# A change to a kernel

A Trainium2 kernel in raw Bass. Each change is traced through the code before it is run; then its result is given, and at the end why.

## The inputs

From the reference program:

~~~python
D_MODEL = 1024
BATCH = 1
SEQ = 1024
DEPTH = 1
DEC_BATCH = 1
DEC_SEQ = 32
PAST_LEN = 256
CHUNK = 64
MEM_LEN = 256
HG_HEADS = 4
HG_DIM = 128
HG_WIDTH = HG_HEADS * HG_DIM
FX_HEADS = 8
FX_DIM = 64
FX_WIDTH = FX_HEADS * FX_DIM
MIX_WIDTH = HG_WIDTH + FX_WIDTH
IN_COLS = 4 * HG_WIDTH + 3 * FX_WIDTH + FX_HEADS
Q_BLOCK = 128
XA_HEADS = 4
XA_DIM = D_MODEL // XA_HEADS
N_GROUPS = 4
EXPERTS_PER_GROUP = 8
N_EXPERTS = N_GROUPS * EXPERTS_PER_GROUP
TOP_K = 2
D_EXPERT = 512
ROW_BLOCK = 128
LN_EPS = 1e-5
RMS_EPS = 1e-6
DN_ALPHA = (2 * DEPTH) ** 0.25
DN_BETA = (8 * DEPTH) ** -0.25
kernel_name = 'hymba_style_hgrn2_fox_hmoe_stream_step'
F32 = jnp.float32
~~~

The reference program's inputs, by name, type and shape:

~~~text
x_prompt: float32 [1, 1024, 1024]
x_sample: float32 [1, 32, 1024]
cache_fox_k: float32 [1, 1, 256, 8, 64]
cache_fox_v: float32 [1, 1, 256, 8, 64]
cache_fox_logf: float32 [1, 1, 256, 8]
state_hgrn: float32 [1, 1, 4, 128, 128]
cache_mem_k: float32 [1, 1, 256, 4, 256]
cache_mem_v: float32 [1, 1, 256, 4, 256]
mem_prompt: float32 [1, 256, 1024]
w_in: float32 [1, 1024, 3592]
fox_fbias: float32 [1, 8]
hgrn_lb: float32 [2, 512]
hgrn_norm_g: float32 [1, 512]
w_out: float32 [1, 1024, 1024]
ln1_g: float32 [1, 1024]
ln1_b: float32 [1, 1024]
xa_wq: float32 [1, 1024, 1024]
xa_wk: float32 [1, 1024, 1024]
xa_wv: float32 [1, 1024, 1024]
xa_wo: float32 [1, 1024, 1024]
ln2_g: float32 [1, 1024]
ln2_b: float32 [1, 1024]
moe_w_group: float32 [1, 1024, 4]
moe_b_group: float32 [1, 4]
moe_w_expert: float32 [1, 1024, 32]
moe_b_expert: float32 [1, 32]
moe_w_gate: float32 [1, 32, 1024, 512]
moe_w_up: float32 [1, 32, 1024, 512]
moe_w_down: float32 [1, 32, 512, 1024]
ln3_g: float32 [1, 1024]
ln3_b: float32 [1, 1024]
~~~

## The kernel

This version passes the check below. Parts that the changes do not touch are left out, as marked.

~~~python
import numpy as np
import concourse.bass as bass
from concourse import mybir
from contextlib import ExitStack
F32 = mybir.dt.float32
I32 = mybir.dt.int32
U32 = mybir.dt.uint32
ALU = mybir.AluOpType
ACT = mybir.ActivationFunctionType
AX = mybir.AxisListType
P = 128
D = 1024
KD = D // P
SEQ, DEC = 1024, 32
T = SEQ + DEC
NT = (T + P - 1) // P
PAST, MEM = 256, 256
HH, HD = 4, 128
FH, FD = 8, 64
XH, XD = 4, 256
G, EG = 4, 8
NE = G * EG
DE = 512
KE = DE // P
NOVER = (2 * T) // P
NB = NE + NOVER
ALPHA = 2.0 ** 0.25
LN_EPS, RMS_EPS = 1e-5, 1e-6
BANK = 512
BIG = 1.0e30
KX = FD + 2
CLAMP = 80.0
CHUNKS = ((0, 512), (512, 512), (1024, DEC))
C_HG, C_FX = HH * HD, FH * FD
def rows_of(t):
    return P if t < NT - 1 else DEC
def cols_of(t):
    return slice(t * P, t * P + rows_of(t))
def build(nc, io):
    ctx = ExitStack()
    with ctx:
        def sem(name):
            return ctx.enter_context(nc.semaphore(name))
        NCONST = 1920
        consts = ctx.enter_context(nc.sbuf_tensor("consts", [P, NCONST], F32))
        cpos = [0]
        def const(n):
            a = cpos[0]
            cpos[0] += n
            assert cpos[0] <= NCONST, cpos[0]
            return consts[:, a:a + n]
# ... lines 52 to 55 left out
        before = const(P)
# ... lines 57 to 73 left out
        lnv = const(2)
        rstd = const(2)
# ... lines 76 to 79 left out
        tables = const(2 * NB)
        tok_tab, gate_tab = tables[:, 0:NB], tables[:, NB:2 * NB]
        tok_idx = const(NB).bitcast(U32)
        dest_i = const(2 * NT).bitcast(U32).rearrange("p (k t) -> p k t", t=NT)
        over_f = const(NOVER + 1)
        over_i = const(NOVER + 1).bitcast(I32)
        gate2 = const(2)
        eps_ln = const(1)
        eps_rms = const(1)
        one_col = const(1)
        ARENA = 51200
        arena = ctx.enter_context(nc.sbuf_tensor("arena", [P, ARENA], F32))
        XT, W, MIX = 0, KD * T, KD * T + 8192
        R = MIX + KD * T
        def at(a, n):
            assert a + n <= ARENA, (a, n)
            return arena[:, a:a + n]
        def view(_at, names, **n):
            size = 1
            for v in n.values():
                size *= v
            return at(_at, size).rearrange(f"p ({names}) -> p {names}", **n)
# ... lines 102 to 133 left out
        Q_IN, K_IN, Q_ALL, MIDDLE, K_END = range(5)
# ... lines 135 to 150 left out
        EXP = [0, 12288]
        wg = [view(a, "k n", k=KD, n=DE) for a in EXP]
        wu = [view(a + 4096, "k n", k=KD, n=DE) for a in EXP]
        wd = [view(a + 8192, "k n", k=KE, n=D) for a in EXP]
        xe = view(R + 9216, "a n", a=2, n=D)
        xeT = view(R + 11264, "a b t", a=2, b=8, t=P)
        hh = view(R + 13312, "a n", a=2, n=DE)
        hhT = view(R + 14336, "a b t", a=2, b=KE, t=P)
        ye = view(R + 15360, "a n", a=2, n=D)
        sg = at(R + 17408, DE)
        ln3_par = view(R + 17920, "i n", i=2, n=D)
        rt = [R + 23552]
        def route(names, **n):
            size = 1
            for v in n.values():
                size *= v
            rt[0] += size
            return view(rt[0] - size, names, **n)
# ... lines 169 to 180 left out
        overs = route("i e", i=4, e=NE)
        over3 = route("j e", j=NOVER, e=NE)
        pick = route("a t", a=2, t=P)
        place = route("a n", a=2, n=2 * NB)
# ... lines 185 to 187 left out
        psum = ctx.enter_context(nc.psum_tensor("psum", [P, 8 * BANK], F32))
        x2_dram = nc.dram_tensor("x2_rows", [T, D], F32, kind="Internal").ap()
        y_dram = nc.dram_tensor("y_blocks", [NB * P, D], F32, kind="Internal").ap()
# ... lines 191 to 225 left out
        top_ready = sem("top_ready")
        wg_in, wu_in, wd_in = ([sem(f"{n}_in{i}") for i in range(2)] for n in ("wg", "wu", "wd"))
        xe_in = [sem(f"xe_in{i}") for i in range(2)]
        y_out = [sem(f"y_out{i}") for i in range(2)]
        gu_done, xt_done, ht_done, y_done = (sem(n) for n in ("gu_done", "xt_done", "ht_done", "y_done"))
        g_exp, xt_ready, h_ready, hT_ready, y_ready = (sem(n) for n in ("g_exp", "xt_ready", "h_ready", "hT_ready", "y_ready"))
        gate_ready = sem("gate_ready")
        o_w, o_x, o_step, o_y = (sem(n) for n in ("o_w", "o_x", "o_step", "o_y"))
        o_gate = sem("o_gate")
        g_in = [sem(f"g_in{i}") for i in range(2)]
        sum_ready = sem("sum_ready")
        fin_ready = sem("fin_ready")
        jobs, bank_last, taken = {}, {}, {"act": 0, "dve": 0}
        def free_banks(pe, key, banks, consumer):
            need = {}
            for b in banks:
                if b in bank_last:
                    _, _, c, n = jobs[bank_last[b]]
                    need[c] = max(need.get(c, 0), n + 1)
            for c, n in need.items():
                pe.wait_ge(evac[c], n)
            if consumer is not None:
                enter_job(key, banks, consumer)
            return psum[:, banks[0] * BANK:(banks[-1] + 1) * BANK]
        def enter_job(key, banks, consumer):
            assert key not in jobs
            jobs[key] = (len(jobs) + 1, banks, consumer, taken[consumer])
            taken[consumer] += 1
            for b in banks:
                bank_last[b] = key
        def filled(eng, key):
            n, banks, _, _ = jobs[key]
            eng.wait_ge(pe_done, n)
            return psum[:, banks[0] * BANK:(banks[-1] + 1) * BANK]
        def emptied(eng, key):
            _, _, c, n = jobs[key]
            eng.wait_ge(evac[c], n + 1)
        used = {"act": 0, "dve": 0}
        def take(ins, key):
            _, _, c, n = jobs[key]
            assert used[c] == n, (key, used[c], n)
            used[c] += 1
            ins.then_inc(evac[c], 1)
        def chain_of(eng, s):
            n = [0]
            def link(ins):
                n[0] += 1
                ins.then_inc(s, 1)
                eng.wait_ge(s, n[0])
            return link
        w_in = io["w_in"][0]
        w_p = w_in.rearrange("(p k) n -> p k n", k=KD)
        off = {n: i * 512 for i, n in enumerate(("zq", "zf", "zi", "zg", "fq", "fk", "fv", "ff"))}
        def halves(w):
            v = w.rearrange("(k p) n -> p k n", p=P)
            return v[:, 0:4, :], v[:, 4:8, :]
        def colhalf(w, s):
            return w.rearrange("(p k) n -> p k n", k=KD)[:, :, s * 512:(s + 1) * 512]
        W_ORDER = ["fk", "fq", "fv", "zf", "zq", "zg", "zi", "wo1", "wo0", "wk0", "wk1", "wv0", "wv1",
                   "wq0", "wq1", "xo1", "xo0"]
        W_LAST = {"fk": ("FK", NT - 1), "fq": ("FQ", 3), "fv": ("FV", NT - 1), "zf": ("ZF", 3), "zq": ("ZQ", 3),
# ... lines 287 to 289 left out
        def slot_of(name):
            return W_ORDER.index(name) % 2
        def weights(eng, name):
            n = W_ORDER.index(name)
            eng.wait_ge(w_loaded[n % 2], 16 * (n // 2 + 1))
            return wslot[n % 2]
        assert slot_of("wo0") == 0 and slot_of("xo0") == 0
        FOX = [(i, h) for i in range(NT) for h in range(FH)]
        def key_blocks(i, h):
            if i < NT - 1:
                return [(ka[0:KX, h, j * P:(j + 1) * P], fv[:, j, h * FD:(h + 1) * FD], P) for j in range(i + 1)]
            return [(kac[0:KX, h, j * P:(j + 1) * P], fvc[:, j, h * FD:(h + 1) * FD], P) for j in range(2)] + \
                [(ka[0:KX, h, SEQ:T], fv[0:DEC, NT - 1, h * FD:(h + 1) * FD], DEC)]
        def score_cols(i):
            return (i + 1) * P if i < NT - 1 else PAST + DEC
        HG = [(h, c) for h in range(HH) for c in range(NT)]
        block = ctx.enter_context(nc.Block())
        @block.tensor
        def _(pe):
            mm = nc.tensor.matmul
            def turn(out, a):
                n = a.shape[0]
                return nc.tensor.transpose(out, a, ident[0:n, 0:n])
            def columns(key, banks, consumer, lhs, rhs, m=P, chunks=CHUNKS):
                ps = free_banks(pe, key, banks, consumer)
                for k in range(KD):
                    for c0, n in chunks:
                        last = mm(ps[0:m, c0:c0 + n], lhs(k), rhs[:, k, c0:c0 + n], start=(k == 0), stop=(k == KD - 1))
                last.then_inc(pe_done, 1)
            def rows(key, banks, consumer, lhs, rhs, n, width=512):
                ps = free_banks(pe, key, banks, consumer)
                for k in range(KD):
                    for c in range(width // 512):
                        last = mm(ps[0:n, c * 512:(c + 1) * 512], lhs(k), rhs(k, c), start=(k == 0), stop=(k == KD - 1))
                last.then_inc(pe_done, 1)
            pe.wait_ge(consts_ready, 1)
            def turn_keys(key, banks, src, n, j):
                ps = free_banks(pe, key, banks, "act")
                for h in range(4):
                    last = turn(ps[0:FD, h * P:h * P + n], src[0:n, (4 * j + h) * FD:(4 * j + h + 1) * FD])
                last.then_inc(pe_done, 1)
# ... lines 331 to 376 left out
            for s in range(len(FOX) + 6):
# ... lines 378 to 403 left out
                if 0 <= s - 3 < len(FOX):
# ... lines 405 to 416 left out
                    if h == FH - 1:
                        enter_job(("O", i), [6 + i % 2], "dve")
                        last.then_inc(pe_done, 1)
                if s >= 13 and s % 8 == 5:
                    i = (s - 13) // 8
                    pe.wait_ge(fo_ready, i + 1)
# ... lines 423 to 435 left out
            def hg_state(h, c):
                return states[:, h % 2, {0: None, NT - 1: 9}.get(c, c), :] if c else None
            def hg_norm(h):
                pe.wait_ge(sq_ready, h + 1)
                ps = free_banks(pe, ("SS", h), [0, 1, 2], "act")
                for c0, n in CHUNKS:
                    last = mm(ps[:, c0:c0 + n], ones, tmp[:, c0:c0 + n], start=True, stop=True)
                last.then_inc(pe_done, 1)
            for s in range(len(HG) + 2):
# ... lines 445 to 468 left out
                if 0 <= s - 2 < len(HG):
                    h, c = HG[s - 2]
                    n = rows_of(c)
                    A = hA[h % 2]
# ... lines 473 to 482 left out
                    last.then_inc(pe_done, 1)
                    if c == 4 and h > 0:
                        hg_norm(h - 1)
            hg_norm(HH - 1)
            def turn_rows(key, banks, consumer, src, n, strided=True):
                ps = free_banks(pe, key, banks, consumer)
                for k in range(KD):
                    a = src[0:n, k:D:KD] if strided else src[0:n, k * P:(k + 1) * P]
                    last = turn(ps[:, k * P:k * P + n], a)
                last.then_inc(pe_done, 1)
# ... lines 493 to 531 left out
            for s in range(NT + 2):
                if s < NT:
                    n, g = rows_of(s), int(s == NT - 1)
                    ps = free_banks(pe, ("XS", s), [0, 1], "act")
                    for h in range(XH):
# ... lines 537 to 540 left out
                if 1 <= s <= NT:
                    u = s - 1
                    n, g = rows_of(u), int(u == NT - 1)
                    pe.wait_ge(xp_ready, u + 1)
                    ps = free_banks(pe, ("XPT", u), pair[ring[0] % 2], "act")
# ... lines 546 to 591 left out
            B_G, B_U, B_H, B_X, B_Y = (psum[:, a * BANK:b * BANK] for a, b in ((0, 1), (1, 2), (2, 3), (4, 6), (6, 8)))
            def x_turned(b):
                for k in range(KD):
                    last = turn(B_X[:, k * P:(k + 1) * P], xe[:, b, k:D:KD])
                return last
            def gate_up(b, up_loaded=None):
                for k in range(KD):
                    last = mm(B_G, xeT[:, b, k, :], wg[b][:, k, :], start=(k == 0), stop=(k == KD - 1))
                if up_loaded is not None:
                    pe.wait_ge(wu_in[b], up_loaded)
                for k in range(KD):
                    last = mm(B_U, xeT[:, b, k, :], wu[b][:, k, :], start=(k == 0), stop=(k == KD - 1))
                return last
            def h_turned(b):
                for k in range(KE):
                    last = turn(B_H[:, k * P:(k + 1) * P], hh[:, b, k:DE:KE])
                return last
            def down(b):
                for k in range(KE):
                    for c in range(2):
                        last = mm(B_Y[:, c * 512:(c + 1) * 512], hhT[:, b, k, :], wd[b][:, k, c * 512:(c + 1) * 512],
                                  start=(k == 0), stop=(k == KE - 1))
                return last
            def step(e, b, j, first=False, last_one=False):
                pe.wait_ge(xt_ready, e + 1)
                pe.wait_ge(wg_in[b], 16 * j + 16)
                if not first:
                    pe.wait_ge(h_ready, e)
                gate_up(b, 16 * j + 16).then_inc(gu_done, 1)
                if not first:
                    pe.wait_ge(hT_ready, e - 1)
                    h_turned(1 - b).then_inc(ht_done, 1)
                if not last_one:
                    pe.wait_ge(xe_in[1 - b], 16 * j + 16 + 16 * b)
                    x_turned(1 - b).then_inc(xt_done, 1)
                if not first:
                    pe.wait_ge(hT_ready, e)
                    pe.wait_ge(wd_in[1 - b], 16 * j + 16 * b)
                    pe.wait_ge(y_ready, e - 1)
                    down(1 - b).then_inc(y_done, 1)
            pe.wait_ge(xe_in[0], 16)
            x_turned(0).then_inc(xt_done, 1)
            step(0, 0, 0, first=True)
            with pe.Fori(0, NE // 2 - 1) as i:
                step(2 * i + 1, 1, i)
                step(2 * i + 2, 0, i + 1)
            step(NE - 1, 1, NE // 2 - 1, last_one=True)
            pe.wait_ge(h_ready, NE)
            h_turned(1).then_inc(ht_done, 1)
            pe.wait_ge(hT_ready, NE)
            pe.wait_ge(wd_in[1], 16 * (NE // 2))
            pe.wait_ge(y_ready, NE - 1)
            down(1).then_inc(y_done, 1)
            pe.wait_ge(tables_ready, 1)
            n_over = pe.value_load(over_i[0:1, NOVER:NOVER + 1], min_val=0, max_val=NOVER)
            with pe.Fori(0, NOVER) as j:
                with pe.If(j < n_over):
                    pe.wait_ge(o_x, 16 * j + 16)
                    pe.wait_ge(y_ready, NE)
                    x_turned(0).then_inc(o_step, 1)
                    pe.wait_ge(o_step, 6 * j + 2)
                    pe.wait_ge(o_w, 48 * j + 48)
                    gate_up(0).then_inc(o_step, 1)
                    pe.wait_ge(o_gate, 2 * j + 1)
                    h_turned(0).then_inc(o_step, 1)
                    pe.wait_ge(o_step, 6 * j + 5)
                    pe.wait_ge(o_y, 17 * j)
                    down(0).then_inc(o_step, 1)
        @block.sync
        def _(sp):
            with nc.allow_non_contiguous_dma(reason="small parameters by column"):
                sp.dma_start(x_in[:, 0, :], io["x_prompt"][0, 0:P, :]).then_inc(x_loaded[0], 16)
                sp.dma_start(wslot[0], w_p[:, :, off["fk"]:off["fk"] + 512]).then_inc(w_loaded[0], 16)
                sp.dma_start(x_in[:, 1:4, :], io["x_prompt"][0, P:4 * P, :].rearrange("(t p) n -> p t n", p=P)).then_inc(x_loaded[1], 16)
                sp.dma_start(x_in[:, 4:8, :], io["x_prompt"][0, 4 * P:8 * P, :].rearrange("(t p) n -> p t n", p=P)).then_inc(x_loaded[2], 16)
                sp.dma_start(x_in[0:DEC, 8, :], io["x_sample"][0]).then_inc(x_loaded[3], 16)
                col = lambda a: a.rearrange("(h p) -> p h", p=P)
                pars = [(w_ff, w_p[:, :, off["ff"]:off["ff"] + FH]),
                        (fbias[0:FH, :], io["fox_fbias"][0].rearrange("(p a) -> p a", a=1)),
                        (lbr[:, 0, :], col(io["hgrn_lb"][0])), (lbr[:, 1, :], col(io["hgrn_lb"][1])),
                        (gain, col(io["hgrn_norm_g"][0])),
                        (w_rt[:, :, 0:G], io["moe_w_group"][0].rearrange("(p k) n -> p k n", k=KD)),
                        (w_rt[:, :, G:G + NE], io["moe_w_expert"][0].rearrange("(p k) n -> p k n", k=KD)),
                        (b_rt[:, 0:G], io["moe_b_group"].to_broadcast([P, G])),
                        (b_rt[:, G:G + NE], io["moe_b_expert"].to_broadcast([P, NE]))]
                for dst, src in pars:
# ... lines 678 to 683 left out
            def store(dst, src, s=None):
                outs[0] += 16
                sp.dma_start(dst, src).then_inc(out_done, 16)
            def load(name):
# ... lines 688 to 690 left out
                if name[0:2] in ("wo", "xo"):
                    h = int(name[2])
                    src = halves(io["w_out"][0] if name[0:2] == "wo" else io["xa_wo"][0])[h]
                    dst = wrows[:, 4 * h:4 * h + 4, :]
                elif name[0] == "w":
                    src, dst = colhalf(io["xa_" + name[0:2]][0], int(name[2])), wslot[n % 2]
                else:
                    src, dst = w_p[:, :, off[name]:off[name] + 512], wslot[n % 2]
# ... lines 699 to 721 left out
            def states_out(h):
                emptied(sp, ("DS", h * NT + NT - 1))
                sp.dma_start(io["state_p"][h], states[:, h % 2, 8, :]).then_inc(state_out[h % 2], 16)
                sp.dma_start(io["state_s"][h], states[:, h % 2, 0, :]).then_inc(state_out[h % 2], 16)
# ... lines 726 to 741 left out
            def rows_in(t):
                return io["x_prompt"][0, t * P:(t + 1) * P, :] if t < NT - 1 else io["x_sample"][0]
# ... lines 744 to 765 left out
            for t in range(NT):
                sp.wait_ge(ln_ready, NT + t + 1)
                sp.dma_start(x2_dram[t * P:t * P + rows_of(t), :], x2[0:rows_of(t), t, :]).then_inc(x2_stored, 16)
            gate_w = io["moe_w_gate"][0].rearrange("e (p k) n -> e p k n", k=KD)
            up_w = io["moe_w_up"][0].rearrange("e (p k) n -> e p k n", k=KD)
            down_w = io["moe_w_down"][0].rearrange("e (p k) n -> e p k n", k=KE)
            def expert(b, e):
                sp.dma_start(wg[b], gate_w[e]).then_inc(wg_in[b], 16)
                sp.dma_start(wu[b], up_w[e]).then_inc(wu_in[b], 16)
                sp.dma_start(wd[b], down_w[e]).then_inc(wd_in[b], 16)
            sp.wait_ge(pe_done, jobs[("RT", NT - 1)][0])
            expert(0, 0)
            expert(1, 1)
            def dyn(w, e):
                return w[bass.ds(e, 1)].rearrange("a p k n -> (a p) k n")
            with sp.Fori(0, NE // 2 - 1) as i:
                for b in range(2):
                    e = 2 * i + 2 + b
                    sp.wait_ge(gu_done, 2 * i + b + 1)
                    sp.dma_start(wg[b], dyn(gate_w, e)).then_inc(wg_in[b], 16)
                    sp.dma_start(wu[b], dyn(up_w, e)).then_inc(wu_in[b], 16)
                    sp.wait_ge(y_done, 2 * i + b + 1)
                    sp.dma_start(wd[b], dyn(down_w, e)).then_inc(wd_in[b], 16)
            sp.wait_ge(tables_ready, 1)
            n_over = sp.value_load(over_i[0:1, NOVER:NOVER + 1], min_val=0, max_val=NOVER)
            sp.wait_ge(y_done, NE)
            with sp.Fori(0, NOVER) as j:
                with sp.If(j < n_over):
                    e = sp.value_load(over_i[0:1, bass.ds(j, 1)], min_val=0, max_val=NE - 1)
                    sp.wait_ge(o_step, 6 * j)
                    sp.dma_start(wg[0], dyn(gate_w, e)).then_inc(o_w, 16)
                    sp.dma_start(wu[0], dyn(up_w, e)).then_inc(o_w, 16)
                    sp.dma_start(wd[0], dyn(down_w, e)).then_inc(o_w, 16)
            for t in range(NT):
                sp.wait_ge(ln_ready, 2 * NT + t + 1)
                dst = io["y_p"][t * P:(t + 1) * P, :] if t < NT - 1 else io["y_s"]
                store(dst, x1[0:rows_of(t), t, :])
            sp.wait_ge(out_done, outs[0])
            sp.wait_ge(fk_out, 32)
            sp.wait_ge(zeros_out, 16)
            sp.wait_ge(fv_out, 32)
            sp.wait_ge(mem_out, 16)
            for i in range(2):
                sp.wait_ge(state_out[i], 32 * HH // 2)
                sp.wait_ge(y_out[i], 16 * NE // 2)
        @block.scalar
        def _(act):
            A = nc.scalar.activation
            link = chain_of(act, act_chain)
            def copy_job(key, out, src):
                take(A(out, src, ACT.Copy), key)
            def turned_keys(key, dst, col, n, j):
                ps = filled(act, key).rearrange("p (h t) -> p h t", t=P)
                copy_job(key, dst[0:FD, 4 * j:4 * j + 4, col:col + n], ps[0:FD, :, 0:n])
            act.wait_ge(zeros_ready, 1)
            act.dma_start(y_dram[NE * P:NB * P, :].rearrange("(j p) n -> p j n", p=P),
                          zeros.unsqueeze(1).to_broadcast([P, NOVER, D])).then_inc(zeros_out, 16)
            act.wait_ge(lb_maxed, 1)
            A(lbr[:, :, :], lbr[:, :, :], ACT.Exp).then_inc(lb_exped, 1)
            act.wait_ge(consts_ready, 1)
            for t in range(NT):
# ... lines 827 to 832 left out
            act.wait_ge(ff_nabs, 1)
            A(ffe[0:FH, :], ffe[0:FH, :], ACT.Exp).then_inc(ff_exped, 1)
            act.wait_ge(ff_exped, 1)
            A(ffe[0:FH, :], ffe[0:FH, :], ACT.Ln, bias=1.0).then_inc(ff_logged, 1)
# ... lines 837 to 842 left out
            for m in range(4):
                ps = filled(act, ("FQ", m))
                A(qa[0:FD, 2 * m, :], ps[0:FD, 0:T], ACT.Copy, scale=FD ** -0.5)
                take(A(qa[0:FD, 2 * m + 1, :], ps[FD:P, 0:T], ACT.Copy, scale=FD ** -0.5), ("FQ", m))
            act.wait_ge(fk_out, 32)
            for s in range(len(FOX) + 6):
                if s < len(FOX):
# ... lines 850 to 855 left out
                    nq, n = rows_of(i), score_cols(i)
                    take(A(probs[0:nq, s % 2, 0:n], ps[0:nq, 0:n], ACT.Exp, bias=nmax[0:nq, s % 4:s % 4 + 1],
                           accum_out=rsum[0:nq, i % 4, h:h + 1]), ("S", s))
                u = s - 2
                if 0 <= u < len(FOX) and ("PT", u, 1) in jobs:
                    i, h = FOX[u]
                    nb = len(key_blocks(i, h)) - 4
                    ps = filled(act, ("PT", u, 1)).rearrange("p (b t) -> p b t", t=P)
                    copy_job(("PT", u, 1), probsT[:, u % 2, 4:4 + nb, :], ps[:, 0:nb, :])
                if s >= 13 and s % 8 == 5:
                    i = (s - 13) // 8
                    ps = filled(act, ("OT", i)).rearrange("p (b t) -> p b t", t=P)
# ... lines 868 to 871 left out
            for m in range(HH):
                ps = filled(act, ("ZF", m))
                take(A(hk[:, m, :], ps[:, 0:T], ACT.Exp, scale=-1.0), ("ZF", m))
            def log_f(h):
                act.wait_ge(f_ready, h + 1)
                A(hb[:, h, :], hk[:, h, :], ACT.Ln).then_inc(f_logged, 1)
            def gate_exp(m):
                ps = filled(act, ("ZG", m))
                if m:
                    act.wait_ge(evac["dve"], jobs[("ZG", m - 1)][3] + 1)
                A(tmp, ps[:, 0:T], ACT.Exp, scale=-1.0).then_inc(g_exped, 1)
            def head_exps(h):
                H = hA[h % 2]
                act.wait_ge(arg_in_ready, h + 1)
                act.wait_ge(arg_mid_ready, h + 1)
                act.wait_ge(arg_end_ready, h + 1)
                A(H[:, K_IN, :], H[:, Q_IN, :], ACT.Exp, scale=-1.0)
                link(A(H[:, Q_ALL, :], hb[:, h, :], ACT.Exp))
                A(H[:, Q_IN, :], H[:, Q_IN, :], ACT.Exp)
                A(H[:, MIDDLE, 0:SEQ], H[:, MIDDLE, 0:SEQ], ACT.Exp)
                A(ebend[:, h, 0:NT - 1], hb[:, h, P - 1:SEQ:P], ACT.Exp)
                A(ebend[:, h, NT - 1:NT], hb[:, h, T - 1:T], ACT.Exp)
                A(H[:, K_END, :], H[:, K_END, :], ACT.Exp).then_inc(exp_done, 1)
            act.wait_ge(fv_out, 32)
            for h in range(HH):
# ... lines 897 to 901 left out
            def rms(h):
                ps = filled(act, ("SS", h))
                take(A(tmp, ps[:, 0:T], ACT.Ln, bias=eps_rms, scale=1.0 / HD), ("SS", h))
                emptied(act, ("SS", h))
                A(tmp, tmp, ACT.Exp, scale=-0.5).then_inc(rms_ready, 1)
            for s in range(len(HG) + 2):
                if s < len(HG):
                    n = rows_of(HG[s][1])
                    copy_job(("KE", s), keT[0:n, s % 3, :], filled(act, ("KE", s))[0:n, 0:P])
                if 0 <= s - 2 < len(HG):
                    h, c = HG[s - 2]
                    n = rows_of(c)
                    copy_job(("HO", s - 2), hq[:, h, c * P:c * P + n], filled(act, ("HO", s - 2))[:, 0:n])
                    if c == 4 and h > 0:
                        rms(h - 1)
                    if c == NT - 1:
# ... lines 918 to 924 left out
            def ln_scale(u, n):
                act.wait_ge(var_ready, u + 1)
                link(A(lnv[0:n, u % 2:u % 2 + 1], meanvar[0:n, u % 2, 1:2], ACT.Ln, bias=eps_ln[0:n, :]))
                A(rstd[0:n, u % 2:u % 2 + 1], lnv[0:n, u % 2:u % 2 + 1], ACT.Exp, scale=-0.5).then_inc(rstd_ready, 1)
            for i in range(2):
                act.wait_ge(state_out[i], 32 * HH // 2)
# ... lines 931 to 948 left out
            for s in range(NT + 2):
                if s < NT:
# ... lines 951 to 955 left out
                    for h in range(XH):
                        last = A(xp[0:n, s % 2, h, :], ps[0:n, h * MEM:(h + 1) * MEM], ACT.Exp, scale=XD ** -0.5,
                                 bias=xmx[0:n, s % 2, h:h + 1], accum_out=xsm[0:n, s % 2, h:h + 1])
                    take(last, ("XS", s))
# ... lines 960 to 964 left out
                    ln_scale(NT + u, n)
                if s >= 2:
                    u = s - 2
                    n = rows_of(u)
                    ps = filled(act, ("X2T", u)).rearrange("p (k t) -> p k t", t=P)
                    copy_job(("X2T", u), x2T[:, u % 2, :, 0:n], ps[:, :, 0:n])
            for i in range(2):
                act.wait_ge(route_sum, i + 1)
                if i == 0:
                    A(gl, gl, ACT.Exp).then_inc(route_exped, 1)
                else:
                    A(vals[:, 4, :], vals[:, 4, :], ACT.Exp).then_inc(route_exped, 1)
            B_G, B_X, B_Y = psum[:, 0:512], psum[:, 2048:3072], psum[:, 3072:4096]
            def copy_x(b):
                return A(xeT[:, b, :, :], B_X.rearrange("p (k t) -> p k t", t=P), ACT.Copy)
            def y_rows(e, b, j):
                act.wait_ge(y_done, e + 1)
                act.wait_ge(gate_ready, e + 1)
                act.wait_ge(y_out[b], 16 * j)
                A(ye[:, b, :], B_Y, ACT.Copy, scale=gate2[:, b:b + 1]).then_inc(y_ready, 1)
                act.wait_ge(y_ready, e + 1)
                act.dma_start(y_dram[bass.ds(e * P, P), :], ye[:, b, :]).then_inc(y_out[b], 16)
            def act_step(e, b, j, first=False, last_one=False):
                act.wait_ge(gu_done, e + 1)
                if not first:
                    act.wait_ge(h_ready, e)
                A(sg, B_G, ACT.Exp, scale=-1.0).then_inc(g_exp, 1)
                if not last_one:
                    act.wait_ge(xt_done, e + 2)
                    copy_x(1 - b).then_inc(xt_ready, 1)
                if not first:
                    y_rows(e - 1, 1 - b, j + b - 1)
            act.wait_ge(xt_done, 1)
            copy_x(0).then_inc(xt_ready, 1)
            act_step(0, 0, 0, first=True)
            with act.Fori(0, NE // 2 - 1) as i:
                act_step(2 * i + 1, 1, i)
                act_step(2 * i + 2, 0, i + 1)
            act_step(NE - 1, 1, NE // 2 - 1, last_one=True)
            y_rows(NE - 1, 1, NE // 2 - 1)
            act.wait_ge(tables_ready, 1)
            n_over = act.value_load(over_i[0:1, NOVER:NOVER + 1], min_val=0, max_val=NOVER)
            with act.Fori(0, NOVER) as j:
                with act.If(j < n_over):
                    act.wait_ge(o_step, 6 * j + 1)
                    copy_x(0).then_inc(o_step, 1)
                    act.wait_ge(o_step, 6 * j + 3)
                    A(sg, B_G, ACT.Exp, scale=-1.0).then_inc(g_exp, 1)
                    act.wait_ge(o_step, 6 * j + 6)
                    act.wait_ge(y_out[0], 16 * (NE // 2))
                    act.wait_ge(o_gate, 2 * j + 2)
                    act.wait_ge(o_y, 17 * j)
                    A(ye[:, 0, :], B_Y, ACT.Copy, scale=gate2[:, 0:1]).then_inc(o_y, 1)
                    act.wait_ge(o_y, 17 * j + 1)
                    act.dma_start(y_dram[bass.ds(j * P + NE * P, P), :], ye[:, 0, :]).then_inc(o_y, 16)
            act.wait_ge(o_y, n_over * 17)
            act.wait_ge(y_out[0], 16 * (NE // 2))
            act.wait_ge(y_out[1], 16 * (NE // 2))
            A(lnv[:, 0:1], lnv[:, 0:1], ACT.Copy).then_inc(fin_ready, 1)
            for t in range(NT):
                ln_scale(2 * NT + t, rows_of(t))
        @block.vector
        def _(dve):
            V = nc.vector
            link = chain_of(dve, dve_chain)
            TS, TT, STT = V.tensor_scalar, V.tensor_tensor, V.scalar_tensor_tensor
            def copy_job(key, out, src):
                take(V.tensor_copy(out, src), key)
            dve.wait_ge(par_loaded, 16 * 9)
            link(TT(lbm, lbr[:, 0, :], lbr[:, 1, :], ALU.max))
            TT(lbr[:, 0, :], lbr[:, 0, :], lbm, ALU.subtract)
            TT(lbr[:, 1, :], lbr[:, 1, :], lbm, ALU.subtract).then_inc(lb_maxed, 1)
            dve.wait_ge(lb_exped, 1)
            link(TT(lbs, lbr[:, 0, :], lbr[:, 1, :], ALU.add))
            link(V.reciprocal(lbs, lbs))
            TT(lb, lbr[:, 0, :], lbs, ALU.mult)
            link(TT(lb1, lbr[:, 1, :], lbs, ALU.mult))
# ... lines 1042 to 1057 left out
            def running(out, src, start):
                keep = one_col[0:FH, :].to_broadcast([FH, src.shape[1]])
                return V.tensor_tensor_scan(out, keep, src, start, ALU.mult, ALU.add)
# ... lines 1061 to 1071 left out
            for s in range(len(FOX) + 6):
# ... lines 1073 to 1080 left out
                if 0 <= u < len(FOX):
# ... lines 1082 to 1089 left out
                    else:
                        V.tensor_copy(probsT[:, u % 2, 0:2, 0:nq], ps[:, 0:2, 0:nq])
                        copy_job(("PT", u, 0), probsT[0:DEC, u % 2, 2, 0:nq], ps[0:DEC, 2, 0:nq])
                if s >= 10 and s % 8 == 2:
                    i = (s - 10) // 8
                    nq = rows_of(i)
# ... lines 1096 to 1119 left out
            def middle_arg(h):
                dve.wait_ge(b_ready, h + 1)
                b = hb[:, h, 0:SEQ].rearrange("p (c l) -> p c l", l=P)
                o = hA[h % 2][:, MIDDLE, 0:SEQ].rearrange("p (c l) -> p c l", l=P)
                mid = b[:, :, 63:64].to_broadcast([P, 8, 64])
                TT(o[:, :, 0:64], mid, b[:, :, 0:64], ALU.subtract)
                TT(o[:, :, 64:P], b[:, :, 64:P], mid, ALU.subtract).then_inc(arg_mid_ready, 1)
            def queries(h):
                dve.wait_ge(exp_done, h + 1)
                H = hA[h % 2]
                TT(H[:, Q_IN, :], H[:, Q_IN, :], hq[:, h, :], ALU.mult)
                TT(H[:, Q_ALL, :], H[:, Q_ALL, :], hq[:, h, :], ALU.mult)
                o = H[:, MIDDLE, 0:SEQ].rearrange("p (c l) -> p c l", l=P)[:, :, 64:P]
                q = hq[:, h, 0:SEQ].rearrange("p (c l) -> p c l", l=P)[:, :, 64:P]
                TT(o, o, q, ALU.mult).then_inc(hA_dve, 1)
# ... lines 1135 to 1150 left out
            def read_out(h):
                dve.wait_ge(rms_ready, h + 1)
                link(TT(hq[:, h, :], hq[:, h, :], tmp, ALU.mult))
                TT(mixT[:, h, :], mixT[:, h, :], hq[:, h, :], ALU.mult).then_inc(hg_ready, 1)
            for s in range(len(HG) + 2):
# ... lines 1156 to 1164 left out
                if 0 <= s - 1 < len(HG):
                    h, c = HG[s - 1]
                    ps = filled(dve, ("DS", s - 1))
                    S = states[:, h % 2]
# ... lines 1169 to 1178 left out
                if 0 <= s - 2 < len(HG):
                    h, c = HG[s - 2]
                    if c == 4 and h > 0:
                        read_out(h - 1)
                    if c == NT - 1 and h + 2 < HH:
                        dve.wait_ge(pe_done, jobs[("HO", s - 2)][0])
                        middle_arg(h + 2)
                    if c == 2 and 1 <= h < HH - 1:
                        queries(h + 1)
            read_out(HH - 1)
            def add_and_norm(u, t, key, res, par):
                n = rows_of(t)
                y = x1[0:n, t, :]
                ps = filled(dve, key)
                take(STT(y, res, ALPHA, ps[0:n, :], ALU.mult, ALU.add), key)
                dve.wait_ge(evac["dve"], jobs[key][3] + 1)
                norm(u, t)
            def norm(u, t):
                n = rows_of(t)
                y = x1[0:n, t, :]
                V.bn_stats(stats[0:n, u % 2, 0:6], y[:, 0:512])
                link(V.bn_stats(stats[0:n, u % 2, 6:12], y[:, 512:D]))
                V.bn_aggr(meanvar[0:n, u % 2, :], stats[0:n, u % 2, :]).then_inc(var_ready, 1)
                dve.wait_ge(var_ready, u + 1)
                dve.wait_ge(rstd_ready, u + 1)
                TS(y, y, meanvar[0:n, u % 2, 0:1], rstd[0:n, u % 2:u % 2 + 1], ALU.subtract, ALU.mult).then_inc(normed, 1)
            for t in range(NT):
                dve.wait_ge(res_loaded[t % 2], 16 * (t // 2 + 1))
# ... lines 1207 to 1239 left out
            def up(v, n):
                return v.unsqueeze(2).to_broadcast([P, NT, n])
            def along(v, n):
                return v.unsqueeze(1).to_broadcast([P, NT, n])
# ... lines 1244 to 1287 left out
            link(TT(ost, oend, ovn, ALU.subtract))
            for j in range(NOVER):
                last = TS(over3[:, j, :], oend, float(j), None, ALU.is_le)
            link(last)
            link(V.tensor_reduce(over_f[:, 0:NOVER], over3, AX.X, ALU.add))
            link(TS(over_f[:, 0:NOVER], over_f[:, 0:NOVER], float(NE - 1), None, ALU.min))
            link(V.tensor_copy(over_f[:, NOVER:NOVER + 1], oend[:, NE - 1:NE]))
            link(V.tensor_copy(over_i, over_f))
            for k, (sel, RR, OO, EE) in enumerate(((first, R1, O1, E1), (second, R2, O2, E2))):
                for src, dst in ((v, RR), (ost.unsqueeze(1).to_broadcast([P, NT, NE]), OO),
# ... lines 1298 to 1314 left out
            for i in range(2 * NT):
                k, t = i % 2, i // 2
                n = rows_of(t)
                RR, EE, GG = ((R1, E1, GA), (R2, E2, GB))[k]
# ... lines 1319 to 1331 left out
            B_G, B_U, B_H = (psum[:, a * 512:(a + 1) * 512] for a in (0, 1, 2))
            def silu_up(b, n):
                TS(sg, sg, 1.0, None, ALU.add).then_inc(silu_step, 1)
                dve.wait_ge(silu_step, n + 1)
                V.reciprocal(sg, sg).then_inc(silu_step, 1)
                dve.wait_ge(silu_step, n + 2)
                TT(sg, sg, B_G, ALU.mult).then_inc(silu_step, 1)
                dve.wait_ge(silu_step, n + 3)
                return TT(hh[:, b, :], sg, B_U, ALU.mult)
            def h_turned(e, b):
                dve.wait_ge(ht_done, e + 1)
                V.tensor_copy(hhT[:, b], B_H.rearrange("p (k t) -> p k t", t=P)).then_inc(hT_ready, 1)
            def dve_expert(e, b, first=False):
                if not first:
                    h_turned(e - 1, 1 - b)
                dve.wait_ge(g_exp, e + 1)
                silu_up(b, 3 * e).then_inc(h_ready, 1)
                if not first:
                    dve.wait_ge(y_ready, e - 1)
                V.tensor_copy(gate2[:, b:b + 1], gate_tab[:, bass.ds(e, 1)]).then_inc(gate_ready, 1)
            dve_expert(0, 0, first=True)
            with dve.Fori(0, NE // 2 - 1) as i:
                dve_expert(2 * i + 1, 1)
                dve_expert(2 * i + 2, 0)
            dve_expert(NE - 1, 1)
            h_turned(NE - 1, 1)
            n_over = dve.value_load(over_i[0:1, NOVER:NOVER + 1], min_val=0, max_val=NOVER)
            dve.wait_ge(y_ready, NE)
            with dve.Fori(0, NOVER) as j:
                with dve.If(j < n_over):
                    dve.wait_ge(g_exp, j + NE + 1)
                    silu_up(0, 3 * j + 3 * NE).then_inc(o_gate, 1)
                    dve.wait_ge(o_y, 17 * j)
                    V.tensor_copy(gate2[:, 0:1], gate_tab[:, bass.ds(j + NE, 1)]).then_inc(o_gate, 1)
                    dve.wait_ge(o_step, 6 * j + 4)
                    V.tensor_copy(hhT[:, 0], B_H.rearrange("p (k t) -> p k t", t=P)).then_inc(o_step, 1)
            for t in range(NT):
                n, b = rows_of(t), t % 2
                y = x1[0:n, t, :]
                dve.wait_ge(g_in[b], 32 * (t // 2 + 1))
                link(STT(y, y, ALPHA, g1[0:n, b, :], ALU.mult, ALU.add))
                TT(y, y, g2[0:n, b, :], ALU.add).then_inc(sum_ready, 1)
                dve.wait_ge(sum_ready, t + 1)
                norm(2 * NT + t, t)
        @block.gpsimd
        def _(pool):
            Q = nc.gpsimd
            link = chain_of(pool, pool_chain)
            Q.memset(zeros, 0.0).then_inc(zeros_ready, 1)
            link(Q.memset(ones, 1.0))
            link(Q.memset(ident, 0.0))
            link(Q.memset(causal_add, 0.0))
            link(Q.memset(keep_le, 1.0))
            Q.memset(one_col, 1.0)
            Q.memset(eps_ln, LN_EPS)
            link(Q.affine_select(out=ident, in_=ident, compare_op=ALU.not_equal, fill=1.0, base=0,
                                 pattern=[[-1, P]], channel_multiplier=1))
# ... lines 1389 to 1421 left out
            def keys(h):
                pool.wait_ge(exp_done, h + 1)
                H = hA[h % 2]
                Q.tensor_tensor(H[:, K_IN, :], H[:, K_IN, :], hk[:, h, :], ALU.mult)
                Q.tensor_tensor(H[:, K_END, :], H[:, K_END, :], hk[:, h, :], ALU.mult)
                o = H[:, MIDDLE, 0:SEQ].rearrange("p (c l) -> p c l", l=P)[:, :, 0:64]
                k = hk[:, h, 0:SEQ].rearrange("p (c l) -> p c l", l=P)[:, :, 0:64]
                Q.tensor_tensor(o, o, k, ALU.mult).then_inc(hA_pool, 1)
# ... lines 1430 to 1437 left out
            def scale_shift(u, t, g, b):
                n = rows_of(t)
                pool.wait_ge(normed, u + 1)
                y = x1[0:n, t, :]
                link(Q.tensor_tensor(y, y, g[0:n, :], ALU.mult))
                Q.tensor_tensor(y, y, b[0:n, :], ALU.add).then_inc(ln_ready, 1)
# ... lines 1444 to 1459 left out
            def gather(e, b, done):
                pool.indirect_dma_start(out=xe[:, b, :], out_offset=None, in_=x2_dram,
                                        in_offset=bass.IndirectOffsetOnAxis(ap=tok_idx[:, e:e + 1], axis=0))\
                    .then_inc(done, 16)
            for e in range(NE):
                if e >= 2:
                    pool.wait_ge(xt_done, e - 1)
                gather(e, e % 2, xe_in[e % 2])
            n_over = pool.value_load(over_i[0:1, NOVER:NOVER + 1], min_val=0, max_val=NOVER)
            pool.wait_ge(xt_done, NE)
            for j in range(NOVER):
                with pool.If(n_over > j):
                    if j:
                        pool.wait_ge(o_step, 6 * j)
                    gather(NE + j, 0, o_x)
            pool.wait_ge(fin_ready, 1)
            pool.wait_ge(ln3_loaded, 32)
            for t in range(NT):
# ... lines 1478 to 1480 left out
                for k, g in enumerate((g1, g2)):
                    pool.indirect_dma_start(out=g[0:n, b, :], out_offset=None, in_=y_dram,
                                            in_offset=bass.IndirectOffsetOnAxis(ap=dest_i[0:n, k, t:t + 1], axis=0))\
                        .then_inc(g_in[b], 16)
                if t >= 1:
                    scale_shift(2 * NT + t - 1, t - 1, ln3_par[:, 0, :], ln3_par[:, 1, :])
            scale_shift(3 * NT - 1, NT - 1, ln3_par[:, 0, :], ln3_par[:, 1, :])
_INS = ["x_prompt", "x_sample", "cache_fox_k", "cache_fox_v", "cache_fox_logf", "state_hgrn", "cache_mem_k",
# ... lines 1489 to 1491 left out
_OUTS = [("y_p", (SEQ, D)), ("y_s", (DEC, D)), ("fox_k_p", (SEQ, C_FX)), ("fox_v_p", (SEQ, C_FX)),
         ("logf_p", (SEQ, FH)), ("state_p", (HH, HD, HD)), ("mem_k", (MEM, D)), ("mem_v", (MEM, D)),
         ("fox_k_s", (DEC, C_FX)), ("fox_v_s", (DEC, C_FX)), ("logf_s", (DEC, FH)), ("state_s", (HH, HD, HD))]
_SHAPES = [(1, SEQ, D), (1, DEC, D), (1, 1, SEQ, FH, FD), (1, 1, SEQ, FH, FD), (1, 1, SEQ, FH), (1, 1, HH, HD, HD),
           (1, 1, MEM, XH, XD), (1, 1, MEM, XH, XD), (1, 1, DEC, FH, FD), (1, 1, DEC, FH, FD), (1, 1, DEC, FH),
           (1, 1, HH, HD, HD)]
def kernel(**inputs):
    import concourse.bacc as bacc
    from concourse.bass_utils import run_bass_kernel_spmd as run
    nc = bacc.Bacc("TRN2", target_bir_lowering=False, num_devices=1)
    arrays, io = {}, {}
    for name in _INS:
        a = np.ascontiguousarray(inputs[name])
        arrays[f"in_{name}"] = a
        io[name] = nc.dram_tensor(f"in_{name}", a.shape, mybir.dt.from_np(a.dtype), kind="ExternalInput").ap()
    for name, shape in _OUTS:
        io[name] = nc.dram_tensor(f"out_{name}", shape, F32, kind="ExternalOutput").ap()
# ... lines 1509 to 1512 left out
~~~

## The check

Each version is built for the chip and then run in the instruction-level simulator with its race detector on. The run must end, and the outputs must be finite and agree with the reference within bounds. A version can fail by a data race, a semaphore race, a deadlock, NaN or inf, wrong values, a read of memory that it has not written, or a refusal by the build. The simulator fills memory that was never written with NaN and refuses most reads of bytes that still belong to an earlier tile. The race detector takes semaphore waits and drains, with what follows from them, as order. Queue order serves between TensorE's matmuls and transposes, except in the row-tile case below; on another engine it does not order a compute instruction's write after an earlier compute instruction's read, whatever the distance. It also counts as data races, when nothing orders them, two engines on one PSUM bank and 32-partition quadrant, reads included; two matmuls from different row tiles of one tiling mode into one bank and quadrant; and two Pool instructions in which different Q7 cores both read or both write the same 16 partitions, the cores being counted from each operand's start partition. A wait on an engine's compute instruction covers its earlier compute instructions. Most reads of SBUF or PSUM bytes last written under another tensor's name are refused, padding included.

## Change 1, to the kernel above

~~~diff
--- before.py
+++ after.py
@@ -257,6 +257,9 @@
             n, banks, _, _ = jobs[key]
             eng.wait_ge(pe_done, n)
             return psum[:, banks[0] * BANK:(banks[-1] + 1) * BANK]
+        def wait_count(eng, s, n):
+            if not (isinstance(n, int) and n == 0):
+                eng.wait_ge(s, n)
         def emptied(eng, key):
             _, _, c, n = jobs[key]
             eng.wait_ge(evac[c], n + 1)
@@ -619,20 +622,22 @@
                     pe.wait_ge(h_ready, e)
                 gate_up(b, 16 * j + 16).then_inc(gu_done, 1)
                 if not first:
-                    pe.wait_ge(hT_ready, e - 1)
+                    wait_count(pe, hT_ready, e - 1)
                     h_turned(1 - b).then_inc(ht_done, 1)
                 if not last_one:
                     pe.wait_ge(xe_in[1 - b], 16 * j + 16 + 16 * b)
                     x_turned(1 - b).then_inc(xt_done, 1)
                 if not first:
                     pe.wait_ge(hT_ready, e)
-                    pe.wait_ge(wd_in[1 - b], 16 * j + 16 * b)
-                    pe.wait_ge(y_ready, e - 1)
+                    wait_count(pe, wd_in[1 - b], 16 * j + 16 * b)
+                    wait_count(pe, y_ready, e - 1)
                     down(1 - b).then_inc(y_done, 1)
             pe.wait_ge(xe_in[0], 16)
             x_turned(0).then_inc(xt_done, 1)
             step(0, 0, 0, first=True)
-            with pe.Fori(0, NE // 2 - 1) as i:
+            step(1, 1, 0)
+            step(2, 0, 1)
+            with pe.Fori(1, NE // 2 - 1) as i:
                 step(2 * i + 1, 1, i)
                 step(2 * i + 2, 0, i + 1)
             step(NE - 1, 1, NE // 2 - 1, last_one=True)
@@ -644,19 +649,23 @@
             down(1).then_inc(y_done, 1)
             pe.wait_ge(tables_ready, 1)
             n_over = pe.value_load(over_i[0:1, NOVER:NOVER + 1], min_val=0, max_val=NOVER)
-            with pe.Fori(0, NOVER) as j:
+            def spilled(j):
+                pe.wait_ge(o_x, 16 * j + 16)
+                x_turned(0).then_inc(o_step, 1)
+                pe.wait_ge(o_step, 6 * j + 2)
+                pe.wait_ge(o_w, 48 * j + 48)
+                gate_up(0).then_inc(o_step, 1)
+                pe.wait_ge(o_gate, 2 * j + 1)
+                h_turned(0).then_inc(o_step, 1)
+                pe.wait_ge(o_step, 6 * j + 5)
+                wait_count(pe, o_y, 17 * j)
+                down(0).then_inc(o_step, 1)
+            pe.wait_ge(y_ready, NE)
+            with pe.If(n_over > 0):
+                spilled(0)
+            with pe.Fori(1, NOVER) as j:
                 with pe.If(j < n_over):
-                    pe.wait_ge(o_x, 16 * j + 16)
-                    pe.wait_ge(y_ready, NE)
-                    x_turned(0).then_inc(o_step, 1)
-                    pe.wait_ge(o_step, 6 * j + 2)
-                    pe.wait_ge(o_w, 48 * j + 48)
-                    gate_up(0).then_inc(o_step, 1)
-                    pe.wait_ge(o_gate, 2 * j + 1)
-                    h_turned(0).then_inc(o_step, 1)
-                    pe.wait_ge(o_step, 6 * j + 5)
-                    pe.wait_ge(o_y, 17 * j)
-                    down(0).then_inc(o_step, 1)
+                    spilled(j)
         @block.sync
         def _(sp):
             with nc.allow_non_contiguous_dma(reason="small parameters by column"):
@@ -789,13 +798,17 @@
             sp.wait_ge(tables_ready, 1)
             n_over = sp.value_load(over_i[0:1, NOVER:NOVER + 1], min_val=0, max_val=NOVER)
             sp.wait_ge(y_done, NE)
-            with sp.Fori(0, NOVER) as j:
+            def spilled(j):
+                e = sp.value_load(over_i[0:1, bass.ds(j, 1)], min_val=0, max_val=NE - 1)
+                wait_count(sp, o_step, 6 * j)
+                sp.dma_start(wg[0], dyn(gate_w, e)).then_inc(o_w, 16)
+                sp.dma_start(wu[0], dyn(up_w, e)).then_inc(o_w, 16)
+                sp.dma_start(wd[0], dyn(down_w, e)).then_inc(o_w, 16)
+            with sp.If(n_over > 0):
+                spilled(0)
+            with sp.Fori(1, NOVER) as j:
                 with sp.If(j < n_over):
-                    e = sp.value_load(over_i[0:1, bass.ds(j, 1)], min_val=0, max_val=NE - 1)
-                    sp.wait_ge(o_step, 6 * j)
-                    sp.dma_start(wg[0], dyn(gate_w, e)).then_inc(o_w, 16)
-                    sp.dma_start(wu[0], dyn(up_w, e)).then_inc(o_w, 16)
-                    sp.dma_start(wd[0], dyn(down_w, e)).then_inc(o_w, 16)
+                    spilled(j)
             for t in range(NT):
                 sp.wait_ge(ln_ready, 2 * NT + t + 1)
                 dst = io["y_p"][t * P:(t + 1) * P, :] if t < NT - 1 else io["y_s"]
@@ -980,7 +993,7 @@
             def y_rows(e, b, j):
                 act.wait_ge(y_done, e + 1)
                 act.wait_ge(gate_ready, e + 1)
-                act.wait_ge(y_out[b], 16 * j)
+                wait_count(act, y_out[b], 16 * j)
                 A(ye[:, b, :], B_Y, ACT.Copy, scale=gate2[:, b:b + 1]).then_inc(y_ready, 1)
                 act.wait_ge(y_ready, e + 1)
                 act.dma_start(y_dram[bass.ds(e * P, P), :], ye[:, b, :]).then_inc(y_out[b], 16)
@@ -997,27 +1010,33 @@
             act.wait_ge(xt_done, 1)
             copy_x(0).then_inc(xt_ready, 1)
             act_step(0, 0, 0, first=True)
-            with act.Fori(0, NE // 2 - 1) as i:
+            act_step(1, 1, 0)
+            act_step(2, 0, 1)
+            with act.Fori(1, NE // 2 - 1) as i:
                 act_step(2 * i + 1, 1, i)
                 act_step(2 * i + 2, 0, i + 1)
             act_step(NE - 1, 1, NE // 2 - 1, last_one=True)
             y_rows(NE - 1, 1, NE // 2 - 1)
             act.wait_ge(tables_ready, 1)
             n_over = act.value_load(over_i[0:1, NOVER:NOVER + 1], min_val=0, max_val=NOVER)
-            with act.Fori(0, NOVER) as j:
+            def spilled(j):
+                act.wait_ge(o_step, 6 * j + 1)
+                copy_x(0).then_inc(o_step, 1)
+                act.wait_ge(o_step, 6 * j + 3)
+                A(sg, B_G, ACT.Exp, scale=-1.0).then_inc(g_exp, 1)
+                act.wait_ge(o_step, 6 * j + 6)
+                act.wait_ge(o_gate, 2 * j + 2)
+                A(ye[:, 0, :], B_Y, ACT.Copy, scale=gate2[:, 0:1]).then_inc(o_y, 1)
+                act.wait_ge(o_y, 17 * j + 1)
+                act.dma_start(y_dram[bass.ds(j * P + NE * P, P), :], ye[:, 0, :]).then_inc(o_y, 16)
+                act.wait_ge(o_y, 17 * j + 17)
+                A(lnv[:, 0:1], eps_ln, ACT.Copy)
+            act.wait_ge(y_out[0], 16 * (NE // 2))
+            with act.If(n_over > 0):
+                spilled(0)
+            with act.Fori(1, NOVER) as j:
                 with act.If(j < n_over):
-                    act.wait_ge(o_step, 6 * j + 1)
-                    copy_x(0).then_inc(o_step, 1)
-                    act.wait_ge(o_step, 6 * j + 3)
-                    A(sg, B_G, ACT.Exp, scale=-1.0).then_inc(g_exp, 1)
-                    act.wait_ge(o_step, 6 * j + 6)
-                    act.wait_ge(y_out[0], 16 * (NE // 2))
-                    act.wait_ge(o_gate, 2 * j + 2)
-                    act.wait_ge(o_y, 17 * j)
-                    A(ye[:, 0, :], B_Y, ACT.Copy, scale=gate2[:, 0:1]).then_inc(o_y, 1)
-                    act.wait_ge(o_y, 17 * j + 1)
-                    act.dma_start(y_dram[bass.ds(j * P + NE * P, P), :], ye[:, 0, :]).then_inc(o_y, 16)
-            act.wait_ge(o_y, n_over * 17)
+                    spilled(j)
             act.wait_ge(y_out[0], 16 * (NE // 2))
             act.wait_ge(y_out[1], 16 * (NE // 2))
             A(lnv[:, 0:1], lnv[:, 0:1], ACT.Copy).then_inc(fin_ready, 1)
@@ -1347,24 +1366,30 @@
                 dve.wait_ge(g_exp, e + 1)
                 silu_up(b, 3 * e).then_inc(h_ready, 1)
                 if not first:
-                    dve.wait_ge(y_ready, e - 1)
+                    wait_count(dve, y_ready, e - 1)
                 V.tensor_copy(gate2[:, b:b + 1], gate_tab[:, bass.ds(e, 1)]).then_inc(gate_ready, 1)
             dve_expert(0, 0, first=True)
-            with dve.Fori(0, NE // 2 - 1) as i:
+            dve_expert(1, 1)
+            dve_expert(2, 0)
+            with dve.Fori(1, NE // 2 - 1) as i:
                 dve_expert(2 * i + 1, 1)
                 dve_expert(2 * i + 2, 0)
             dve_expert(NE - 1, 1)
             h_turned(NE - 1, 1)
             n_over = dve.value_load(over_i[0:1, NOVER:NOVER + 1], min_val=0, max_val=NOVER)
             dve.wait_ge(y_ready, NE)
-            with dve.Fori(0, NOVER) as j:
+            def spilled(j):
+                dve.wait_ge(g_exp, j + NE + 1)
+                silu_up(0, 3 * j + 3 * NE).then_inc(o_gate, 1)
+                wait_count(dve, o_y, 17 * j)
+                V.tensor_copy(gate2[:, 0:1], gate_tab[:, bass.ds(j + NE, 1)]).then_inc(o_gate, 1)
+                dve.wait_ge(o_step, 6 * j + 4)
+                V.tensor_copy(hhT[:, 0], B_H.rearrange("p (k t) -> p k t", t=P)).then_inc(o_step, 1)
+            with dve.If(n_over > 0):
+                spilled(0)
+            with dve.Fori(1, NOVER) as j:
                 with dve.If(j < n_over):
-                    dve.wait_ge(g_exp, j + NE + 1)
-                    silu_up(0, 3 * j + 3 * NE).then_inc(o_gate, 1)
-                    dve.wait_ge(o_y, 17 * j)
-                    V.tensor_copy(gate2[:, 0:1], gate_tab[:, bass.ds(j + NE, 1)]).then_inc(o_gate, 1)
-                    dve.wait_ge(o_step, 6 * j + 4)
-                    V.tensor_copy(hhT[:, 0], B_H.rearrange("p (k t) -> p k t", t=P)).then_inc(o_step, 1)
+                    spilled(j)
             for t in range(NT):
                 n, b = rows_of(t), t % 2
                 y = x1[0:n, t, :]
~~~

### Trace

1. Hunks in order.
- `wait_count`: skips a wait whose count is the Python integer 0.
- PE `step`: `hT_ready`, `wd_in` and `y_ready` go through it; steps 1 and 2 are peeled.
- PE overflow: body becomes `spilled(j)`, block 0 is peeled, `y_ready >= NE` is hoisted; `o_x`, `o_step`, `o_w`, `o_gate`, `o_y`, banks 0-2 and 4-7.
- SP overflow: block 0 peeled; `wg[0]`, `wu[0]`, `wd[0]`.
- ACT `y_rows`: `y_out` through `wait_count`; steps 1, 2 peeled.
- ACT overflow: `y_out[0]` hoisted, `o_y >= 17*j` and `o_y >= n_over*17` removed, `o_y >= 17*j+17` and `A(lnv[:, 0:1], eps_ln, ACT.Copy)` added.
- DVE: `y_ready` and `o_y` through `wait_count`, experts 1, 2 and block 0 peeled.

2. Does the peeling change the expert counts? PE `step(1, 1, 0)`: `hT_ready >= 0` is skipped, `wd_in[0] >= 16*0+16*1 = 16` stays, `y_ready >= 0` is skipped. `step(2, 0, 1)`: `hT_ready >= 1`, `wd_in[1] >= 16`, `y_ready >= 1`. The loop starts at i = 1 with experts 3 and 4; a middle trip i = 7 does 15 and 16; the last, i = 14, does 29 and 30. `step(31, 1, 15, last_one=True)` follows. No expert is lost or repeated. A skipped wait for 0 held nothing back.

3. ACT: `act_step(1, 1, 0)` calls `y_rows(0, 0, 0)` and skips `y_out[0] >= 0`. `act_step(2, 0, 1)` calls `y_rows(1, 1, 0)` and skips `y_out[1] >= 0`. At i = 1, `y_rows(2, 0, 1)` waits for 16 and `y_rows(3, 1, 1)` for 16, so each `ye` half is reused only after its store. DVE `dve_expert(1, 1)` skips `y_ready >= 0`; `dve_expert(2, 0)` waits for 1 before rewriting `gate2[:, 0:1]`, which ACT read for expert 0. These close.

4. Are the peeled operands legal? `bass.ds(0, 1)`, `bass.ds(32, 1)` and `bass.ds(4096, 128)` are ordinary static slices, in range of `over_i`, `gate_tab` (48 columns) and `y_dram` (6144 rows). On SP, `e` is still a loaded value for `dyn`. The form `If(n_over > 0)` matches Pool's `pool.If(n_over > j)`.

5. Does PE still protect B_X and B_Y in overflow? `pe.wait_ge(y_ready, NE)` now precedes the `If`, so it is met before `spilled(0)`. Expert 31's B_Y read is complete then, so skipping `o_y >= 0` before `down(0)` is harmless. For j = 1, `o_y >= 17` precedes `down(0)`; B_X is free because PE passed `o_step >= 5` in block 0, beyond the copy that made 2. These close.

6. SP block 0: `sp.wait_ge(y_done, NE)` is outside the loop and covers earlier PE reads of slot 0. Block 1 waits for `o_step >= 6`. Pool's gather waits for the same value; its code is unchanged. Nothing opens here.

7. Can different increments now meet an `o_y` wait? Block 0: ACT's copy makes 1, the store adds 16, and ACT waits for 17. Block 1: the copy makes 18, the store 34. Block 15 ends at 272. ACT cannot add the next 1 before the full previous store. The removed `o_y >= 17*j` is covered by the preceding block's `17*j+17`, and the removed total is covered by the last executed block. The Trainium skill's DMA page says the full 16 means all data landed, and every full total is awaited. The semaphore is safe.

8. Does hoisting `y_out[0] >= 256` lose the protection of `ye[:, 0, :]`? It precedes `If(n_over > 0)` on ACT, so block 0 cannot write `ye` before expert 30's store ends. Later blocks have their own store wait. This closes.

9. The new ACT copy reads `eps_ln`, a `[P, 1]` constant that Pool fills with `Q.memset(eps_ln, LN_EPS)`; ACT waited on `consts_ready` long before, though the lines incrementing it are left out. It writes `lnv[:, 0:1]`. Is an earlier read of that column still open? The last column-0 use is u = 16, whose `lnv` read makes `rstd`. The u = 17 `link` waits on a later ACT instruction and so covers that read. The write is ordered after it.

10. Between blocks, is the write of `lnv` ordered with the next one? In block 1 ACT waits for `o_y >= 18`, made by the `ye` copy that follows block 0's `lnv` copy on ACT. That wait covers the earlier ACT instruction. Write after write across blocks is ordered.

11. What follows the last executed block? The ACT order is:
`act.wait_ge(o_y, 17 * j + 17)`
`A(lnv[:, 0:1], eps_ln, ACT.Copy)`
then branches, `act.wait_ge(y_out[0], ...)`, `act.wait_ge(y_out[1], ...)`, and
`A(lnv[:, 0:1], lnv[:, 0:1], ACT.Copy).then_inc(fin_ready, 1)`.
The new copy carries no increment. Both `y_out` counts are 256, completed by the expert stores, which were issued before it. Neither wait depends on it. The next datapath instruction reads and rewrites the 128 elements that the new copy writes.

12. Is there other order between these two copies? The `o_y` wait precedes the first, so it does not cover its completion. `act_chain` is not used here. With n_over = 1, `spilled(0)` is followed only by untaken branches; with n_over = 16 the last trip has the same tail. The branches are sequencer work and no printed drain lies between. The Trainium skill's Vector engine page reports a same-engine read after write without a semaphore reading stale, with a like case for ScalarE's accumulator output. It does not measure this plain ACT pair, but queue order alone is not accepted by the race detector outside TensorE. `ln_scale` itself uses `link` between writing `lnv` and reading it.

13. Was this present before? Earlier, the final copy read `lnv` last written by `ln_scale`, whose `link` completed that write. The new write makes the pair unordered whenever at least one overflow block runs. The value copied is finite and later overwritten by `ln_scale(18, ...)`, so it would not spoil an output. If n_over is 0, neither `spilled` body runs and the pair does not arise. There are 2112 assignments, averaging 66 per expert against blocks of 128; the routing data is not printed.

14. DVE `spilled(0)`: `g_exp >= 33`, `silu_up(0, 96)`, then `gate2` is rewritten without a zero wait; `dve.wait_ge(y_ready, NE)` has covered its readers. Block 1 waits for `o_y >= 17`. No further fault appears.

15. The peeling and counts hold. The one opened place is the unsynchronised `lnv` write followed by ACT's read and write of it for `fin_ready`. It is met on the overflow path, so a data race is forecast; a run without overflow would escape it.

Verdict before the run: it fails with a data race (chance of passing: 40 in 100).

### Result

The version failed with a data race.

~~~text
RaceCondition: Single-core race (core 0)
READ(consts) without proper synchronization with prior op WRITE(consts) which is Activation instruction #524, but this READ is only synchronized with Activation instructions through #522.
Prior Instruction I-5784 : ACT Activation wait:S[o_y]>=17 out=[dt.float32@consts_set+1301:[[1920, 128], [1, 1]]] in=[dt.float32@consts_set+1599:[[1920, 128], [1, 1]], 0, 1, 0] func=ActivationFunctionType.Copy 
Current Instruction I-5837 : ACT Activation wait:S[y_out1]>=256 out=[dt.float32@consts_set+1301:[[1920, 128], [1, 1]]] in=[dt.float32@consts_set+1301:[[1920, 128], [1, 1]], 0, 1, 0] func=ActivationFunctionType.Copy  update:S[fin_ready]++1
~~~

## Trying a fix

Steps 11 and 12 found it: I-5784 writes consts+1301, `lnv[:, 0:1]`, as Activation #524; I-5837, the `fin_ready` copy, reads it, synchronised only through #522. A repair needs completion order or disjoint bytes; `lnv[:, 1:2]` supplies the latter without adding a semaphore count.

~~~diff
--- before.py
+++ after.py
@@ -1031,5 +1031,5 @@
                 act.dma_start(y_dram[bass.ds(j * P + NE * P, P), :], ye[:, 0, :]).then_inc(o_y, 16)
                 act.wait_ge(o_y, 17 * j + 17)
-                A(lnv[:, 0:1], eps_ln, ACT.Copy)
+                A(lnv[:, 1:2], eps_ln, ACT.Copy)
             act.wait_ge(y_out[0], 16 * (NE // 2))
             with act.If(n_over > 0):
~~~

The final copy then shares no byte with the block copy. The last read of column 1, at u = 17, is covered by the later `y_ready` waits; block copies are separated by `o_y >= 17*j+18`; `ln_scale(19)` follows the link of `ln_scale(18)`, which covers them. No count or space changes. The remaining risk is a second fault that this stop hid, for instance in the peeled code. Chance of passing: 87 in 100.

The patched version passed the check.

The run confirms that moving the unsignalled copy to column 1 closes the pair: the final copy no longer touches its bytes, so this cures the fault rather than quieting it. The patch gives up no part of the change and adds no wait. That column 1 was last read at u = 17 rests partly on left-out lines of the ACT block, which set the `u` of `ln_scale(NT + u, n)`. The pass does not tell how many overflow blocks ran; the patched version was not run on a chip.

## Why change 1 failed

The check takes waits and drains as order and did not accept ACT queue order for this pair, so a write with no increment needs a drain, or a wait that covers a later ACT compute instruction. Before the change the last writer of that column was `ln_scale`, whose `link` supplied it.

Only the checker objects as far as outputs go, by the code: the copied value is never used, because `ln_scale` rewrites all 128 rows of that column before reading them.

The trace in hindsight. The forecast was right. Steps 11 and 12 decided it: "The new copy carries no increment", and nothing else orders the pair. Step 13 left open whether an overflow block runs; the failing run settles that block 0 did. Step 9 leaned on left-out lines for `consts_ready`, but neither run objects to the `eps_ln` read. The patched version passed, so no second fault was hidden behind the first in what the check ran. The peeling and the `o_y` counts of steps 2 and 7 stand unchanged in it.

To carry over. When a change adds a write without an increment on an engine other than TensorE, check that a drain, or a wait that covers a later compute instruction of that engine, stands before the next access to those bytes, or give the write bytes of its own; counts reached by older instructions do not cover it.
